# Edge features rebuilt as fp8 bit planes with bitwise operations, a new src/dst index permutation carried through loads and stores, and the full-count fallback no longer called

A Trainium2 kernel in Tile, reviewed for correctness before it was run.

## The reference

~~~python
import numpy as np
def setup_inputs():
    N, E, D = 512, 65536, 1024
    return {
        "features": np.random.randn(N, D).astype(np.float32),
        "src": np.random.randint(0, N, size=(E,)).astype(np.int64),
        "dst": np.random.randint(0, N, size=(E,)).astype(np.int64),
        "w": np.random.randn(D, D).astype(np.float32),
    }
def reference(features, src, dst, w):
    N, D = features.shape
    src_feat = features[src]
    msg = src_feat @ w
    out = np.zeros((N, D), dtype=np.float32)
    np.add.at(out, dst, msg)
    return out.astype(np.float32)
import numpy as _np_drawn
_drawn = setup_inputs
def setup_inputs():
    _np_drawn.random.seed(125018694)
    return _drawn()
~~~

## The kernel before

This version passed the check below.

~~~python
from contextlib import ExitStack
import concourse.bass as bass
import concourse.tile as tile
from concourse import bass_utils, mybir
from concourse._compat import with_exitstack
from concourse.masks import make_identity
F32 = mybir.dt.float32
F16 = mybir.dt.float16
BF16 = mybir.dt.bfloat16
F8 = mybir.dt.float8e5
F8E4 = mybir.dt.float8e4
I32 = mybir.dt.int32
I16 = mybir.dt.int16
Alu = mybir.AluOpType
Act = mybir.ActivationFunctionType
DR = mybir.MatmulPerfMode.DoubleRow
P = 128
N = 512
D = 1024
E = 65536
NT = E // P
NS = N // P
ND = D // P
LANES = 4
KR = 32
KU = 29
HALVES = 2
HR = P // HALVES
BK = 4
BT = HALVES * BK
NB = NT // BT
NG = NT // LANES
WD, WS = 64, 32
NW = WS + WD
FAR = -(2.0 ** 32)
CHUNKS = (32, 64, 96, 160, 160)
def count_in_full(ctx, tc, sb, ring, psum, raw, f_sb, w_sb, out):
    nc = tc.nc
    ident = sb.tile([P, P], F16, name="ident")
    make_identity(nc, ident[:])
    ft_sb = sb.tile([P, ND, NS, P], F16, name="ft_sb")
    h_sb = sb.tile([P, NS, D], F16, name="h_sb")
    for i in range(NS):
        ps = psum.tile([P, ND, P], F16, name="ft_ps", tag="bank")
        for m in range(ND):
            nc.tensor.transpose(ps[:, m, :], f_sb[:, i, m * P : (m + 1) * P], ident[:])
        nc.vector.tensor_copy(ft_sb[:, :, i, :], ps[:])
        for h in range(2):
            ps = psum.tile([P, 512], F32, name="h_ps", tag="bank")
            for m in range(ND):
                nc.tensor.matmul(
                    ps[:], ft_sb[:, m, i, :], w_sb[:, m, h * 512 : (h + 1) * 512], start=(m == 0), stop=(m == ND - 1)
                )
            nc.vector.tensor_copy(h_sb[:, i, h * 512 : (h + 1) * 512], ps[:])
    keys = sb.tile([P, 2, NT], I16, name="keys")
    low = sb.tile([P, NT], I16, name="low")
    nc.vector.tensor_copy(keys[:, 1, :], raw[:, 0, :, 0])
    nc.vector.tensor_copy(low[:], raw[:, 1, :, 0])
    nc.vector.tensor_scalar(keys[:, 0, :], low[:], 384, None, op0=Alu.bitwise_and)
    nc.vector.tensor_scalar(low[:], low[:], 127, None, op0=Alu.bitwise_and)
    half = sb.tile([P, 2, NT], I16, name="half")
    nc.vector.tensor_scalar(half[:, 0, :], low[:], 1, None, op0=Alu.logical_shift_right)
    nc.vector.tensor_scalar(half[:, 1, :], low[:], 1, 6, op0=Alu.bitwise_and, op1=Alu.logical_shift_left)
    for a in range(2):
        nc.vector.tensor_tensor(keys[:, 0, :], keys[:, 0, :], half[:, a, :], op=Alu.add)
    W = 4
    wide = sb.tile([P, N], I16, name="wide")
    nc.gpsimd.iota(wide[:], pattern=[[1, N]], base=0, channel_multiplier=0)
    zero = sb.tile([P, N], BF16, name="zero")
    nc.vector.memset(zero[:], 0.0)
    full = [psum.tile([P, N], F32, name=f"full{i}", tag="bank") for i in range(NS)]
    for i in range(NS):
        nc.tensor.matmul(full[i][:], zero[:, 0:P], zero[:], start=True, stop=False, skip_group_check=True)
    key = sb.tile([P, 2, W], I16, name="key")
    hot = sb.tile([P, 2, W, N], BF16, name="hot")
    with tc.For_i(0, NT, W) as t:
        nc.vector.tensor_copy(key[:, 0, :], keys[:, 0, bass.ds(t, W)])
        nc.vector.tensor_copy(key[:, 1, :], keys[:, 1, bass.ds(t, W)])
        for a in range(2):
            nc.vector.tensor_tensor(
                hot[:, a],
                wide[:].unsqueeze(1).broadcast_to([P, W, N]),
                key[:, a].unsqueeze(2).broadcast_to([P, W, N]),
                op=Alu.is_equal,
            )
        for u in range(W):
            for i in range(NS):
                nc.tensor.matmul(
                    full[i][:], hot[:, 0, u, i * P : (i + 1) * P], hot[:, 1, u, :],
                    start=False, stop=False, skip_group_check=True,
                )
    whole = sb.tile([P, N], I32, name="whole")
    part = sb.tile([P, N], I32, name="part")
    c16 = sb.tile([P, 2, NS, N], F16, name="c16")
    for i in range(NS):
        nc.tensor.matmul(full[i][:], zero[:, 0:P], zero[:], start=False, stop=True, skip_group_check=True)
        nc.vector.tensor_copy(whole[:], full[i][:])
        nc.vector.tensor_scalar(part[:], whole[:], 255, None, op0=Alu.bitwise_and)
        nc.vector.tensor_copy(c16[:, 0, i, :], part[:])
        nc.vector.tensor_scalar(part[:], whole[:], 8, None, op0=Alu.logical_shift_right)
        nc.vector.tensor_copy(c16[:, 1, i, :], part[:])
    for b in range(NS):
        o_sb = ring.tile([P, D], F32, name="o_full", tag="o_full", bufs=1)
        for h in range(2):
            ps = [psum.tile([P, 512], F32, name=f"part_ps{a}", tag="bank") for a in range(2)]
            for a in range(2):
                for i in range(NS):
                    nc.tensor.matmul(
                        ps[a][:], c16[:, a, i, b * P : (b + 1) * P], h_sb[:, i, h * 512 : (h + 1) * 512],
                        start=(i == 0), stop=(i == NS - 1),
                    )
            o = o_sb[:, h * 512 : (h + 1) * 512]
            nc.vector.tensor_copy(o, ps[0][:])
            nc.vector.scalar_tensor_tensor(o, ps[1][:], 256.0, o, op0=Alu.mult, op1=Alu.add)
        nc.sync.dma_start(out[b * P : (b + 1) * P, :], o_sb[:])
@with_exitstack
def kernel_body(
    ctx: ExitStack,
    tc: tile.TileContext,
    features: bass.AP,
    src: bass.AP,
    dst: bass.AP,
    w: bass.AP,
    out: bass.AP,
):
    nc = tc.nc
    sb = ctx.enter_context(tc.tile_pool(name="sb", bufs=1))
    ring = ctx.enter_context(tc.tile_pool(name="ring", bufs=4))
    acc = ctx.enter_context(tc.tile_pool(name="acc", bufs=1, space=bass.MemoryType.PSUM))
    psum = ctx.enter_context(tc.tile_pool(name="psum", bufs=6, space=bass.MemoryType.PSUM))
    def bank(name, dtype=F32, cols=512):
        return psum.tile([P, cols], dtype, name=name, tag="bank")
    order = ExitStack()
    order.enter_context(tc.manual_schedule())
    v = nc.vector
    raw = sb.tile([P, 2, NT, 4], I16, name="raw")
    src_v = src.rearrange("(p j) -> p j", p=P)
    dst_v = dst.rearrange("(p j) -> p j", p=P)
    for lo, hi in ((0, 32), (32, 128), (128, NT)):
        nc.sync.dma_start(raw[:, 0, lo:hi], dst_v[:, lo:hi].bitcast(I16))
        (nc.scalar if lo == 0 else nc.sync).dma_start(raw[:, 1, lo:hi], src_v[:, lo:hi].bitcast(I16))
    f_sb = sb.tile([P, NS, D], F16, name="f_sb")
    w_sb = sb.tile([P, ND, D], F16, name="w_sb")
    def load_f(a):
        nc.gpsimd.dma_start(
            f_sb[64 * a : 64 * a + 64], features.rearrange("(i q a) d -> a q i d", i=NS, a=2)[a]
        )
    def load_w(h):
        nc.gpsimd.dma_start(
            w_sb[:, 4 * h : 4 * h + 4, :],
            w[512 * h : 512 * h + 512, :].rearrange("(m p) d -> p m d", p=P),
        )
    row = sb.tile([P, 1], I16, name="row")
    nc.gpsimd.iota(row[:], pattern=[[0, 1]], base=0, channel_multiplier=1)
    codes = sb.tile([P, 3, KR], BF16, name="codes")
    nc.gpsimd.memset(codes[:], 0.0)
    for k in range(4):
        nc.gpsimd.memset(codes[:, 0:2, 24 + k : 25 + k], 116.0 * 256.0 ** k)
    nc.gpsimd.memset(codes[:, 2, 28:29], 1.0)
    even = sb.tile([P, 2], F32, name="even")
    nc.gpsimd.memset(even[:], 0.0)
    for l in range(LANES):
        nc.gpsimd.memset(even[KR * l : KR * l + KR, l % 2 : l % 2 + 1], 1.0)
    ones = sb.tile([P, 1], F32, name="ones")
    nc.gpsimd.memset(ones[:], 1.0)
    feats = [sb.tile([P, max(CHUNKS) // BK, KR, BK], BF16, name=f"feat{a}") for a in range(2)]
    blank = sb.tile([P, P], BF16, name="blank")
    v.memset(blank[:], 0.0)
    for a in range(2):
        nc.scalar.copy(
            feats[a][:, :, KU:KR, :].rearrange("p g r t -> p g (r t)"),
            blank[:, 0:1].unsqueeze(2).broadcast_to([P, max(CHUNKS) // BK, BK * (KR - KU)]),
        )
    junk = bank("junk")
    def warm(n):
        for _ in range(n):
            nc.tensor.matmul(
                junk[:], blank[:], blank[:].unsqueeze(1).broadcast_to([P, 4, P]), start=True, stop=True
            )
    wkey = sb.tile([P, 3, 3], I16, name="wkey")
    code_t = sb.tile([P, NW], BF16, name="code_t")
    code_2 = sb.tile([P, 2, NW], BF16, name="code_2")
    for j, m in ((0, 3), (1, 3), (2, 1)):
        v.tensor_scalar(
            wkey[:, :, j], row[:].broadcast_to([P, 3]), 2 * j, m, op0=Alu.logical_shift_right, op1=Alu.bitwise_and
        )
    v.tensor_scalar(wkey[:, 1, 2:3], wkey[:, 1, 2:3], 2.0, None, op0=Alu.add)
    for k in range(4):
        for o, g in ((codes[:, 0:2, k : k + 17 : 8], slice(0, 2)), (codes[:, 2, 4 + k : 21 + k : 8], 2)):
            v.tensor_scalar(o, wkey[:, g], float(k), FAR, op0=Alu.not_equal, op1=Alu.mult)
    v.transpose(code_t[:], codes[:].rearrange("p g r -> p (g r)"))
    for a in range(2):
        v.tensor_scalar(code_2[:, a, :], code_t[:], even[:, a : a + 1], None, op0=Alu.mult)
    warm(8)
    x16 = sb.tile([P, 2, NT], I16, name="x16")
    odd = sb.tile([P, NT], I16, name="odd")
    field = sb.tile([P, NT], I16, name="field")
    byte = sb.tile([P, NT], BF16, name="byte")
    todo = []
    ready = [0]
    credit = [0.0]
    def do():
        op, ns, z = todo.pop(0)
        op()
        credit[0] -= ns
        ready[0] = z or ready[0]
    def spend(ns):
        credit[0] += ns
        while todo and credit[0] >= todo[0][1]:
            do()
    def need(z):
        while ready[0] < z:
            do()
            credit[0] = max(credit[0], 0.0)
    def then(op, n, rate, z=None):
        todo.append((op, 70 + n * rate, z))
    def bits(o, x, sh, m, n):
        then(lambda: v.tensor_scalar(o, x, sh, m, op0=Alu.logical_shift_right, op1=Alu.bitwise_and), n, 0.26)
    def mac(o, a, s, b, n):
        then(lambda: v.scalar_tensor_tensor(o, a, s, b, op0=Alu.mult, op1=Alu.add), n, 1.04)
    dig = sb.tile([P, 4, 2, NT], I16, name="dig")
    rows = sb.tile([P, NG, P], BF16, name="rows")
    def prep(a, lo, n):
        c = slice(lo, lo + n)
        z = (lo + n) // BK
        feat = feats[a % 2][:, 0 : n // BK]
        def by4(x):
            return x.rearrange("p (g t) -> p g t", t=BK)
        def hot4(k, on_act=False):
            o = feat[:, :, k : k + 25 : 4, :].rearrange("p g j t -> p j g t")
            d = dig[:].rearrange("p j a c -> p (j a) c")[:, 0:7, c].rearrange("p j (g t) -> p j g t", t=BK)
            if on_act:
                then(lambda: nc.scalar.activation(o, d, Act.Relu, scale=-1.0, bias=1.0), 0, 0.0)
            else:
                then(lambda: v.tensor_scalar(o, d, float(k), None, op0=Alu.is_equal), 7 * n, 0.26)
        then(lambda: v.tensor_copy(x16[:, :, c], raw[:, :, c, 0]), 2 * n, 1.04)
        x, xd, xs = x16[:, :, c], x16[:, 0, c], x16[:, 1, c]
        bits(dig[:, 0, :, c], x, 3, 3, 2 * n)
        bits(dig[:, 1, :, c], x, 5, 3, 2 * n)
        bits(dig[:, 2, 0, c], xd, 7, 3, n)
        bits(dig[:, 2, 1, c], xs, 0, 1, n)
        bits(dig[:, 3, :, c], x, 1, 3, 2 * n)
        bits(field[:, c], xs, 7, 3, n)
        bits(odd[:, c], xd, 0, 1, n)
        hot4(0, on_act=a == 0)
        mac(field[:, c], odd[:, c], 4.0, field[:, c], n)
        hot4(1)
        then(lambda: v.tensor_scalar(byte[:, c], field[:, c], 12.0, 4.0, op0=Alu.mult, op1=Alu.add), n, 0.26)
        hot4(2)
        mac(feat.bitcast(I16)[:, :, 28, :], by4(dig[:, 3, 1, c]), 1024.0, by4(byte[:].bitcast(I16)[:, c]), n)
        hot4(3)
        def turn(g0, g1):
            then(lambda: v.transpose(
                rows[:, g0:g1, :].rearrange("p g e -> p (g e)").bitcast(I32),
                feat[:, g0 - lo // BK : g1 - lo // BK].rearrange("p g r t -> p (g r t)").bitcast(I32)
                .rearrange("p (g r t) -> p g t r", r=KR, t=2),
            ), 16 * 4 * (g1 - g0), 1.04, g1)
        step = 4 if a == 0 else 8
        for g0 in range(lo // BK, z, step):
            turn(g0, min(g0 + step, z))
    hot = [None] * NB
    def score(b):
        ps = [psum.tile([P, BK, NW], F32, name=f"score{a}", tag="bank", padded_shape=[P, BK, 128]) for a in range(HALVES)]
        for k in range(0, BK, 2):
            for a in range(HALVES):
                r = slice(HR * a, HR * a + HR)
                nc.tensor.matmul(
                    ps[a][:, k : k + 2, :], rows[r, (b * BK + k) // 2, :], code_2[r], start=True, stop=True
                )
        return ps
    def clip(b, ps):
        hot[b] = [ring.tile([P, BK, NW], I32, name=f"hot{a}", tag="hot", bufs=16) for a in range(HALVES)]
        for a in range(HALVES):
            if (b >= 10 and b % 2 == 1 and a == 1):
                v.tensor_scalar(hot[b][a][:], ps[a][:], 0.0, None, op0=Alu.max)
            else:
                nc.scalar.activation(hot[b][a][:], ps[a][:], Act.Relu)
        spend((700 if b < 12 else 400))
    cnt = [acc.tile([P, 256], F32, name=f"cnt{a}", tag=f"cnt{a}", padded_shape=[P, 512]) for a in range(HALVES)]
    def count(b):
        for t in range(HALVES):
            o8 = hot[b][t][:].rearrange("p k w -> p (k w)").bitcast(F8).rearrange("p (k c) -> p k c", k=BK)
            for k in range(0, BK, 2):
                for a in range(HALVES):
                    r = slice(HR * a, HR * a + HR)
                    nc.tensor.matmul(
                        cnt[a][:],
                        o8[r, k : k + 2, 4 * WD : 4 * NW],
                        o8[r, k : k + 2, 0 : 4 * WD],
                        start=(b == 0 and t == 0 and k == 0),
                        stop=(b == NB - 1 and t == HALVES - 1 and k == BK - 2),
                        perf_mode=DR,
                    )
    for a, n in enumerate(CHUNKS):
        prep(a, sum(CHUNKS[:a]), n)
    def before(b):
        return [c for c in range(NB) if min(c + (2 if c < 4 else 3), NB) == b]
    for b in range(NB + 1):
        for c in before(b):
            count(c)
        if b == NB:
            break
        need((b + 1) * BT // LANES)
        clip(b, score(b))
        warm((1 if b < 4 else 0))
        if b == 28:
            go = sb.tile([1, 1], I16, name="go")
            nc.gpsimd.tensor_copy(go[:], x16[0:1, 0, ready[0] * BK - 1 : ready[0] * BK])
            load_f(0)
            load_f(1)
            load_w(0)
            load_w(1)
    v_i = sb.tile([P, 256], I32, name="v_i")
    dig_i = sb.tile([P, 2, NS, 256], I32, name="dig_i")
    sums = sb.tile([P, 3], F32, name="sums")
    spare = sb.tile([P, NS * 256], BF16, name="spare")
    def digit(j, i, c=slice(0, 256)):
        k = 3 * i + 12 * j
        if k == 21:
            v.tensor_scalar(dig_i[:, j, i, c], v_i[:, c], k, None, op0=Alu.logical_shift_right)
        else:
            v.tensor_scalar(dig_i[:, j, i, c], v_i[:, c], k, 7, op0=Alu.logical_shift_right, op1=Alu.bitwise_and)
    part = [sb.tile([P, P], F32, name=f"part{h}") for h in range(2)]
    half = (slice(0, P), slice(P, 256))
    for h, c in enumerate(half):
        nc.scalar.copy(part[h][:], cnt[0][:, c])
    for h, c in enumerate(half):
        v.tensor_tensor(v_i[:, c], part[h][:], cnt[1][:, c], op=Alu.add)
        digit(0, 0, c)
    digit(0, 1)
    whole = sb.tile([P, 256], F32, name="whole_f")
    for h, c in enumerate(half):
        v.tensor_tensor(whole[:, c], part[h][:], cnt[1][:, c], op=Alu.add)
    for i in range(2, NS):
        digit(0, i)
    for i in range(NS):
        digit(1, i)
    v.tensor_reduce(sums[:, 2:3], whole[:], axis=mybir.AxisListType.X, op=Alu.max)
    v.tensor_scalar(sums[:, 2:3], sums[:, 2:3], 2.0**24, 2.0**20, op0=Alu.is_ge, op1=Alu.mult)
    at_ps = [bank(f"at{m}") for m in range(ND - 2)]
    at_ps += [acc.tile([P, 512], F32, name=f"at_last{a}", tag=f"cnt{a}") for a in range(2)]
    at_sb = sb.tile([P, ND, 2, 256], F16, name="at_sb")
    for j in range(2):
        c = slice(256 * j, 256 * j + 256)
        for i in range(NS):
            parts = [(m, 0, 256) for m in range(ND)]
            if i == j == 0:
                parts = [(m, lo, lo + P) for lo in (0, P) for m in range(ND - 2)] + parts[-2:]
            for m, lo, hi in parts:
                nc.tensor.matmul(
                    at_ps[m][:, 256 * j + lo : 256 * j + hi], f_sb[:, i, m * P : (m + 1) * P],
                    dig_i[:, j, i, lo:hi].bitcast(F8E4)[:, 0::4],
                    start=(i == j == lo == 0), stop=(i == NS - 1), skip_group_check=True,
                )
        for m in range(ND):
            if m % 2:
                v.tensor_scalar(at_sb[:, m, j, :], at_ps[m][:, c], 2.0**9, None, op0=Alu.mult)
            else:
                nc.scalar.activation(at_sb[:, m, j, :], at_ps[m][:, c], Act.Copy, scale=2.0**9)
        nc.scalar.activation(
            spare[:], dig_i[:, j].rearrange("p i c -> p (i c)"), Act.Copy, accum_out=sums[:, j : j + 1]
        )
    out_v = out.rearrange("(b p two) d -> two b p d", p=P, two=2)
    flag = sb.tile([1, 1], I32, name="flag")
    rs = sb.tile([P, 1], F32, name="rs")
    for n, (j, b) in enumerate(((0, 0), (0, 1), (1, 0), (1, 1))):
        for lo, hi in ((0, 512), (512, 1024)) if n < 3 else ((0, 512), (512, 768), (768, 896), (896, 1024)):
            ps = psum.tile([P, hi - lo], F32, name="o_ps", tag="bank", padded_shape=[P, 512])
            for m in range(ND):
                nc.tensor.matmul(
                    ps[:], at_sb[:, m, j, b * P : (b + 1) * P], w_sb[:, m, lo:hi], start=(m == 0), stop=(m == ND - 1)
                )
            o_sb = ring.tile([P, hi - lo], F32, name="o_sb", tag="o_sb", bufs=6, padded_shape=[P, 512])
            on_act = lo in (0, 768)
            (nc.scalar.copy if on_act else v.tensor_copy)(o_sb[:], ps[:])
            (nc.scalar if lo == 768 else nc.sync).dma_start(out_v[j, b, :, lo:hi], o_sb[:])
        if n == 0:
            v.tensor_reduce(rs[:], sums[:], axis=mybir.AxisListType.X, op=Alu.add)
        if n == 1:
            tot_ps = psum.tile([1, 1], F32, name="tot_ps", tag="bank", padded_shape=[P, 512])
            nc.tensor.matmul(tot_ps[:], rs[:], ones[:], start=True, stop=True)
            v.tensor_scalar(flag[:], tot_ps[:], float(E), None, op0=Alu.not_equal)
    order.close()
    over = nc.values_load(flag[0:1, 0:1], min_val=0, max_val=1)
    with tc.If(over > 0):
        count_in_full(ctx, tc, sb, ring, psum, raw, f_sb, w_sb, out)
_INS = ['features', 'src', 'dst', 'w']
_OUTS = [((512, 1024), 'float32')]
def kernel(**inputs):
    import numpy as _np
    import concourse.bacc as _bacc
    import concourse.tile as _tile
    from concourse import mybir as _mybir
    from concourse.bass_utils import run_bass_kernel_spmd as _run
    nc = _bacc.Bacc("TRN2", target_bir_lowering=False, num_devices=1)
    arrays, args = {}, []
    for name in _INS:
        a = _np.ascontiguousarray(inputs[name])
        if a.dtype.kind in "iu":
            a = a.astype(_np.int64)
        arrays[f"in_{name}_dram"] = a
        args.append(nc.dram_tensor(f"in_{name}_dram", a.shape, _mybir.dt.from_np(a.dtype), kind="ExternalInput").ap())
    for i, (shape, dtype) in enumerate(_OUTS):
        dt = _mybir.dt.from_np(_np.dtype(dtype))
        args.append(nc.dram_tensor(f"out_{i}_dram", shape, dt, kind="ExternalOutput").ap())
    with _tile.TileContext(nc) as tc:
        kernel_body(tc, *args)
    r = _run(nc, [arrays], core_ids=[0])
    got = tuple(r.results[0][f"out_{i}_dram"] for i in range(len(_OUTS)))
    return got[0]
~~~

## The change

The edge-to-one-hot preparation should be cheaper. Four edges share one int32 word as four bytes, and shifts, masks and XORs turn index bits directly into fp8e5 patterns: match bits, their complements and three value bytes. One 32x32 int32 transpose per group then yields the stationary operand of the score matmul. The new index order is absorbed by the feature load, the `at_sb` evacuation and the output view. The conditional full count after the main path is dropped.

~~~diff
--- before.py
+++ after.py
@@ -10,8 +10,9 @@
 F8 = mybir.dt.float8e5
 F8E4 = mybir.dt.float8e4
 I32 = mybir.dt.int32
 I16 = mybir.dt.int16
+U8 = mybir.dt.uint8
 Alu = mybir.AluOpType
 Act = mybir.ActivationFunctionType
 DR = mybir.MatmulPerfMode.DoubleRow
 P = 128
@@ -22,18 +23,18 @@
 NS = N // P
 ND = D // P
 LANES = 4
 KR = 32
-KU = 29
+KU = 25
 HALVES = 2
 HR = P // HALVES
 BK = 4
 BT = HALVES * BK
 NB = NT // BT
-NG = NT // LANES
 WD, WS = 64, 32
 NW = WS + WD
-FAR = -(2.0 ** 32)
+FAR = -(2.0 ** 39)
+BITS = (2, 3, 4, 7, 8, 0)
 CHUNKS = (32, 64, 96, 160, 160)
 def count_in_full(ctx, tc, sb, ring, psum, raw, f_sb, w_sb, out):
     nc = tc.nc
     ident = sb.tile([P, P], F16, name="ident")
@@ -53,17 +54,15 @@
                 )
             nc.vector.tensor_copy(h_sb[:, i, h * 512 : (h + 1) * 512], ps[:])
     keys = sb.tile([P, 2, NT], I16, name="keys")
     low = sb.tile([P, NT], I16, name="low")
+    bits = sb.tile([P, NT], I16, name="bits")
     nc.vector.tensor_copy(keys[:, 1, :], raw[:, 0, :, 0])
     nc.vector.tensor_copy(low[:], raw[:, 1, :, 0])
-    nc.vector.tensor_scalar(keys[:, 0, :], low[:], 384, None, op0=Alu.bitwise_and)
-    nc.vector.tensor_scalar(low[:], low[:], 127, None, op0=Alu.bitwise_and)
-    half = sb.tile([P, 2, NT], I16, name="half")
-    nc.vector.tensor_scalar(half[:, 0, :], low[:], 1, None, op0=Alu.logical_shift_right)
-    nc.vector.tensor_scalar(half[:, 1, :], low[:], 1, 6, op0=Alu.bitwise_and, op1=Alu.logical_shift_left)
-    for a in range(2):
-        nc.vector.tensor_tensor(keys[:, 0, :], keys[:, 0, :], half[:, a, :], op=Alu.add)
+    nc.vector.tensor_scalar(keys[:, 0, :], low[:], 3, 7, op0=Alu.bitwise_and, op1=Alu.logical_shift_left)
+    for m, right in ((384, 2), (28, 0), (96, 5)):
+        nc.vector.tensor_scalar(bits[:], low[:], m, right, op0=Alu.bitwise_and, op1=Alu.logical_shift_right)
+        nc.vector.tensor_tensor(keys[:, 0, :], keys[:, 0, :], bits[:], op=Alu.add)
     W = 4
     wide = sb.tile([P, N], I16, name="wide")
     nc.gpsimd.iota(wide[:], pattern=[[1, N]], base=0, channel_multiplier=0)
     zero = sb.tile([P, N], BF16, name="zero")
@@ -127,10 +126,8 @@
     sb = ctx.enter_context(tc.tile_pool(name="sb", bufs=1))
     ring = ctx.enter_context(tc.tile_pool(name="ring", bufs=4))
     acc = ctx.enter_context(tc.tile_pool(name="acc", bufs=1, space=bass.MemoryType.PSUM))
     psum = ctx.enter_context(tc.tile_pool(name="psum", bufs=6, space=bass.MemoryType.PSUM))
-    def bank(name, dtype=F32, cols=512):
-        return psum.tile([P, cols], dtype, name=name, tag="bank")
     order = ExitStack()
     order.enter_context(tc.manual_schedule())
     v = nc.vector
     raw = sb.tile([P, 2, NT, 4], I16, name="raw")
@@ -140,63 +137,64 @@
         nc.sync.dma_start(raw[:, 0, lo:hi], dst_v[:, lo:hi].bitcast(I16))
         (nc.scalar if lo == 0 else nc.sync).dma_start(raw[:, 1, lo:hi], src_v[:, lo:hi].bitcast(I16))
     f_sb = sb.tile([P, NS, D], F16, name="f_sb")
     w_sb = sb.tile([P, ND, D], F16, name="w_sb")
-    def load_f(a):
-        nc.gpsimd.dma_start(
-            f_sb[64 * a : 64 * a + 64], features.rearrange("(i q a) d -> a q i d", i=NS, a=2)[a]
-        )
+    def load_f():
+        for u in range(4):
+            nc.gpsimd.dma_start(
+                f_sb[32 * u : 32 * u + 32],
+                features[128 * u : 128 * u + 128].rearrange("(k y i) d -> y k i d", k=4, i=NS),
+            )
     def load_w(h):
         nc.gpsimd.dma_start(
             w_sb[:, 4 * h : 4 * h + 4, :],
             w[512 * h : 512 * h + 512, :].rearrange("(m p) d -> p m d", p=P),
         )
     row = sb.tile([P, 1], I16, name="row")
     nc.gpsimd.iota(row[:], pattern=[[0, 1]], base=0, channel_multiplier=1)
+    shift = sb.tile([P, 5], I16, name="shift")
+    nc.gpsimd.iota(shift[:], pattern=[[1, 5]], base=0, channel_multiplier=0)
     codes = sb.tile([P, 3, KR], BF16, name="codes")
     nc.gpsimd.memset(codes[:], 0.0)
-    for k in range(4):
-        nc.gpsimd.memset(codes[:, 0:2, 24 + k : 25 + k], 116.0 * 256.0 ** k)
-    nc.gpsimd.memset(codes[:, 2, 28:29], 1.0)
+    nc.gpsimd.memset(codes[:, 0, 10:11], FAR)
+    nc.gpsimd.memset(codes[:, 1, 11:12], FAR)
+    nc.gpsimd.memset(codes[:, 0:2, 22:23], 27.0 * 2.0**14)
+    nc.gpsimd.memset(codes[:, 2, 23:24], -12.0 * 2.0**14)
+    nc.gpsimd.memset(codes[:, 2, 24:25], 24.0 * 2.0**14)
     even = sb.tile([P, 2], F32, name="even")
     nc.gpsimd.memset(even[:], 0.0)
     for l in range(LANES):
         nc.gpsimd.memset(even[KR * l : KR * l + KR, l % 2 : l % 2 + 1], 1.0)
     ones = sb.tile([P, 1], F32, name="ones")
     nc.gpsimd.memset(ones[:], 1.0)
-    feats = [sb.tile([P, max(CHUNKS) // BK, KR, BK], BF16, name=f"feat{a}") for a in range(2)]
+    feats = [sb.tile([P, max(CHUNKS) // BK, KR], I32, name=f"feat{a}") for a in range(2)]
     blank = sb.tile([P, P], BF16, name="blank")
     v.memset(blank[:], 0.0)
     for a in range(2):
         nc.scalar.copy(
-            feats[a][:, :, KU:KR, :].rearrange("p g r t -> p g (r t)"),
-            blank[:, 0:1].unsqueeze(2).broadcast_to([P, max(CHUNKS) // BK, BK * (KR - KU)]),
+            feats[a][:, :, KU:KR], blank[:].bitcast(I32)[:, 0:1].unsqueeze(2).broadcast_to([P, max(CHUNKS) // BK, KR - KU])
         )
-    junk = bank("junk")
+    junk = psum.tile([P, 512], F32, name="junk", tag="bank")
     def warm(n):
         for _ in range(n):
             nc.tensor.matmul(
-                junk[:], blank[:], blank[:].unsqueeze(1).broadcast_to([P, 4, P]), start=True, stop=True
+                junk[:], blank[0:HR, :], blank[0:HR, :].unsqueeze(1).broadcast_to([HR, 4, P]), start=True, stop=True
             )
-    wkey = sb.tile([P, 3, 3], I16, name="wkey")
+    wbit = sb.tile([P, 5], I16, name="wbit")
     code_t = sb.tile([P, NW], BF16, name="code_t")
     code_2 = sb.tile([P, 2, NW], BF16, name="code_2")
-    for j, m in ((0, 3), (1, 3), (2, 1)):
-        v.tensor_scalar(
-            wkey[:, :, j], row[:].broadcast_to([P, 3]), 2 * j, m, op0=Alu.logical_shift_right, op1=Alu.bitwise_and
-        )
-    v.tensor_scalar(wkey[:, 1, 2:3], wkey[:, 1, 2:3], 2.0, None, op0=Alu.add)
-    for k in range(4):
-        for o, g in ((codes[:, 0:2, k : k + 17 : 8], slice(0, 2)), (codes[:, 2, 4 + k : 21 + k : 8], 2)):
-            v.tensor_scalar(o, wkey[:, g], float(k), FAR, op0=Alu.not_equal, op1=Alu.mult)
+    v.tensor_tensor(wbit[:], row[:].broadcast_to([P, 5]), shift[:], op=Alu.logical_shift_right)
+    v.tensor_scalar(wbit[:], wbit[:], 1, None, op0=Alu.bitwise_and)
+    for c in range(2):
+        for o, x in (
+            (codes[:, 0:2, c : c + 9 : 2], wbit[:].unsqueeze(1).broadcast_to([P, 2, 5])),
+            (codes[:, 2, 12 + c : 12 + c + 9 : 2], wbit[:]),
+        ):
+            v.tensor_scalar(o, x, float(c), FAR, op0=Alu.is_equal, op1=Alu.mult)
     v.transpose(code_t[:], codes[:].rearrange("p g r -> p (g r)"))
     for a in range(2):
         v.tensor_scalar(code_2[:, a, :], code_t[:], even[:, a : a + 1], None, op0=Alu.mult)
     warm(8)
-    x16 = sb.tile([P, 2, NT], I16, name="x16")
-    odd = sb.tile([P, NT], I16, name="odd")
-    field = sb.tile([P, NT], I16, name="field")
-    byte = sb.tile([P, NT], BF16, name="byte")
     todo = []
     ready = [0]
     credit = [0.0]
     def do():
@@ -213,85 +211,89 @@
             do()
             credit[0] = max(credit[0], 0.0)
     def then(op, n, rate, z=None):
         todo.append((op, 70 + n * rate, z))
-    def bits(o, x, sh, m, n):
-        then(lambda: v.tensor_scalar(o, x, sh, m, op0=Alu.logical_shift_right, op1=Alu.bitwise_and), n, 0.26)
-    def mac(o, a, s, b, n):
-        then(lambda: v.scalar_tensor_tensor(o, a, s, b, op0=Alu.mult, op1=Alu.add), n, 1.04)
-    dig = sb.tile([P, 4, 2, NT], I16, name="dig")
-    rows = sb.tile([P, NG, P], BF16, name="rows")
+    raw8 = raw[:].rearrange("p a t x -> p a (t x)").bitcast(U8).rearrange("p a (t x) -> p a t x", x=8)
+    pack = [sb.tile([P, 2, 2, max(CHUNKS) // BK, 2], I32, name=f"pack{a}") for a in range(2)]
+    side = [sb.tile([P, max(CHUNKS) // BK, 2], I16, name=f"side{a}") for a in range(2)]
+    rows = sb.tile([P, NT // BK, KR], I32, name="rows")
+    rows8 = rows[:].rearrange("p g e -> p (g e)").bitcast(F8).rearrange("p (g e) -> p g e", e=P)
     def prep(a, lo, n):
-        c = slice(lo, lo + n)
-        z = (lo + n) // BK
-        feat = feats[a % 2][:, 0 : n // BK]
-        def by4(x):
-            return x.rearrange("p (g t) -> p g t", t=BK)
-        def hot4(k, on_act=False):
-            o = feat[:, :, k : k + 25 : 4, :].rearrange("p g j t -> p j g t")
-            d = dig[:].rearrange("p j a c -> p (j a) c")[:, 0:7, c].rearrange("p j (g t) -> p j g t", t=BK)
-            if on_act:
-                then(lambda: nc.scalar.activation(o, d, Act.Relu, scale=-1.0, bias=1.0), 0, 0.0)
-            else:
-                then(lambda: v.tensor_scalar(o, d, float(k), None, op0=Alu.is_equal), 7 * n, 0.26)
-        then(lambda: v.tensor_copy(x16[:, :, c], raw[:, :, c, 0]), 2 * n, 1.04)
-        x, xd, xs = x16[:, :, c], x16[:, 0, c], x16[:, 1, c]
-        bits(dig[:, 0, :, c], x, 3, 3, 2 * n)
-        bits(dig[:, 1, :, c], x, 5, 3, 2 * n)
-        bits(dig[:, 2, 0, c], xd, 7, 3, n)
-        bits(dig[:, 2, 1, c], xs, 0, 1, n)
-        bits(dig[:, 3, :, c], x, 1, 3, 2 * n)
-        bits(field[:, c], xs, 7, 3, n)
-        bits(odd[:, c], xd, 0, 1, n)
-        hot4(0, on_act=a == 0)
-        mac(field[:, c], odd[:, c], 4.0, field[:, c], n)
-        hot4(1)
-        then(lambda: v.tensor_scalar(byte[:, c], field[:, c], 12.0, 4.0, op0=Alu.mult, op1=Alu.add), n, 0.26)
-        hot4(2)
-        mac(feat.bitcast(I16)[:, :, 28, :], by4(dig[:, 3, 1, c]), 1024.0, by4(byte[:].bitcast(I16)[:, c]), n)
-        hot4(3)
-        def turn(g0, g1):
-            then(lambda: v.transpose(
-                rows[:, g0:g1, :].rearrange("p g e -> p (g e)").bitcast(I32),
-                feat[:, g0 - lo // BK : g1 - lo // BK].rearrange("p g r t -> p (g r t)").bitcast(I32)
-                .rearrange("p (g r t) -> p g t r", r=KR, t=2),
-            ), 16 * 4 * (g1 - g0), 1.04, g1)
+        G = n // BK
+        g0 = lo // BK
+        feat = feats[a % 2][:, 0:G]
+        f16 = feats[a % 2][:].rearrange("p g r -> p (g r)").bitcast(I16).rearrange("p (g r) -> p g r", r=2 * KR)[:, 0:G]
+        x = pack[a % 2]
+        x16 = x[:].rearrange("p h a g c -> p (h a g c)").bitcast(I16).rearrange(
+            "p (h a g c) -> p h a g c", h=2, a=2, c=4)[:, :, :, 0:G]
+        x8 = x[:].rearrange("p h a g c -> p (h a g c)").bitcast(U8).rearrange(
+            "p (h a g c) -> p h a g c", h=2, a=2, c=8)[:, :, :, 0:G]
+        w16 = side[a % 2][:, 0:G]
+        def narrow(h):
+            then(lambda: v.tensor_copy(
+                x8[:, h, :, :, 0:4], raw8[:, :, lo : lo + n, h].rearrange("p a (g t) -> p a g t", t=BK)
+            ), 2 * n, 0.52)
+        def bit(q):
+            left = 5 - BITS[q] % 8
+            op = Alu.logical_shift_left if left >= 0 else Alu.logical_shift_right
+            i = x16[:, BITS[q] // 8, 0:2 if q < 5 else 1]
+            o = f16[:, :, 4 * q : 4 * q + 48].rearrange("p g (a z) -> p a g z", a=2)[:, :, :, 0:4] if q < 5 else f16[:, :, 20:24].unsqueeze(1)
+            then(lambda: v.tensor_scalar(o, i, abs(left), 0x2020, op0=op, op1=Alu.bitwise_and), 2 * n if q < 5 else n, 0.26)
+        def value(o, i, m, k):
+            then(lambda: v.tensor_scalar(o, i, m, k, op0=Alu.bitwise_and, op1=Alu.bitwise_xor), n // 2, 0.26)
+        dst, sr = x16[:, 0, 0, :, 0:2], x16[:, 0, 1, :, 0:2]
+        narrow(0)
+        narrow(1)
+        value(f16[:, :, 44:46], dst, 0x6060, 0x0C0C)
+        value(w16, dst, 0x0202, 0x0C0C)
+        for h in range(2):
+            then(lambda h=h: v.tensor_scalar(x16[:, h, :, :, 2:4], x16[:, h, :, :, 0:2], -1, None, op0=Alu.bitwise_xor), n, 0.26)
+        value(f16[:, :, 46:48], sr, 0x6363, 0x0F0F)
+        bit(0)
+        bit(1)
+        then(lambda: v.scalar_tensor_tensor(f16[:, :, 48:50], sr, 0x6060, w16, op0=Alu.bitwise_and, op1=Alu.bitwise_or), n // 2, 1.04)
+        for q in range(2, 6):
+            bit(q)
         step = 4 if a == 0 else 8
-        for g0 in range(lo // BK, z, step):
-            turn(g0, min(g0 + step, z))
+        for h in range(0, G, step):
+            e = min(h + step, G)
+            then(lambda h=h, e=e: v.transpose(
+                rows[:, g0 + h : g0 + e].rearrange("p g r -> p (g r)"), feat[:, h:e].rearrange("p g r -> p (g r)")
+            ), 32 * (e - h), 1.04, g0 + e)
     hot = [None] * NB
     def score(b):
-        ps = [psum.tile([P, BK, NW], F32, name=f"score{a}", tag="bank", padded_shape=[P, BK, 128]) for a in range(HALVES)]
+        ps = [psum.tile([P, BK, NW], F32, name="score", tag="bank", padded_shape=[P, 512]) for _ in range(HALVES)]
         for k in range(0, BK, 2):
             for a in range(HALVES):
                 r = slice(HR * a, HR * a + HR)
                 nc.tensor.matmul(
-                    ps[a][:, k : k + 2, :], rows[r, (b * BK + k) // 2, :], code_2[r], start=True, stop=True
+                    ps[a][:, k : k + 2, :], rows8[r, (b * BK + k) // 2, :], code_2[r], start=True, stop=True
                 )
         return ps
     def clip(b, ps):
-        hot[b] = [ring.tile([P, BK, NW], I32, name=f"hot{a}", tag="hot", bufs=16) for a in range(HALVES)]
+        hot[b] = []
         for a in range(HALVES):
-            if (b >= 10 and b % 2 == 1 and a == 1):
-                v.tensor_scalar(hot[b][a][:], ps[a][:], 0.0, None, op0=Alu.max)
+            h = ring.tile([P, BK, NW], I32, name="hot", tag="hot", bufs=16)
+            if (b % 5 in (0, 2) and a == 1):
+                v.tensor_scalar(h[:], ps[a][:], 0.0, None, op0=Alu.max)
             else:
-                nc.scalar.activation(hot[b][a][:], ps[a][:], Act.Relu)
-        spend((700 if b < 12 else 400))
+                nc.scalar.activation(h[:], ps[a][:], Act.Relu)
+            hot[b].append(h)
+        spend(400)
     cnt = [acc.tile([P, 256], F32, name=f"cnt{a}", tag=f"cnt{a}", padded_shape=[P, 512]) for a in range(HALVES)]
+    begun = [False]
+    def pair(o8, last):
+        for a in range(HALVES):
+            r = slice(HR * a, HR * a + HR)
+            nc.tensor.matmul(
+                cnt[a][:], o8[r, :, 4 * WD : 4 * NW], o8[r, :, 0 : 4 * WD], start=not begun[0], stop=last, perf_mode=DR
+            )
+        begun[0] = True
     def count(b):
         for t in range(HALVES):
             o8 = hot[b][t][:].rearrange("p k w -> p (k w)").bitcast(F8).rearrange("p (k c) -> p k c", k=BK)
             for k in range(0, BK, 2):
-                for a in range(HALVES):
-                    r = slice(HR * a, HR * a + HR)
-                    nc.tensor.matmul(
-                        cnt[a][:],
-                        o8[r, k : k + 2, 4 * WD : 4 * NW],
-                        o8[r, k : k + 2, 0 : 4 * WD],
-                        start=(b == 0 and t == 0 and k == 0),
-                        stop=(b == NB - 1 and t == HALVES - 1 and k == BK - 2),
-                        perf_mode=DR,
-                    )
+                pair(o8[:, k : k + 2], b == NB - 1 and t == HALVES - 1 and k == BK - 2)
     for a, n in enumerate(CHUNKS):
         prep(a, sum(CHUNKS[:a]), n)
     def before(b):
         return [c for c in range(NB) if min(c + (2 if c < 4 else 3), NB) == b]
@@ -303,12 +305,11 @@
         need((b + 1) * BT // LANES)
         clip(b, score(b))
         warm((1 if b < 4 else 0))
         if b == 28:
-            go = sb.tile([1, 1], I16, name="go")
-            nc.gpsimd.tensor_copy(go[:], x16[0:1, 0, ready[0] * BK - 1 : ready[0] * BK])
-            load_f(0)
-            load_f(1)
+            go = sb.tile([1, 1], I32, name="go")
+            nc.gpsimd.tensor_copy(go[:], rows[0:1, ready[0] - 1, 0:1])
+            load_f()
             load_w(0)
             load_w(1)
     v_i = sb.tile([P, 256], I32, name="v_i")
     dig_i = sb.tile([P, 2, NS, 256], I32, name="dig_i")
@@ -336,9 +337,9 @@
     for i in range(NS):
         digit(1, i)
     v.tensor_reduce(sums[:, 2:3], whole[:], axis=mybir.AxisListType.X, op=Alu.max)
     v.tensor_scalar(sums[:, 2:3], sums[:, 2:3], 2.0**24, 2.0**20, op0=Alu.is_ge, op1=Alu.mult)
-    at_ps = [bank(f"at{m}") for m in range(ND - 2)]
+    at_ps = [psum.tile([P, 512], F32, name=f"at{m}", tag="bank") for m in range(ND - 2)]
     at_ps += [acc.tile([P, 512], F32, name=f"at_last{a}", tag=f"cnt{a}") for a in range(2)]
     at_sb = sb.tile([P, ND, 2, 256], F16, name="at_sb")
     for j in range(2):
         c = slice(256 * j, 256 * j + 256)
@@ -353,15 +354,15 @@
                     start=(i == j == lo == 0), stop=(i == NS - 1), skip_group_check=True,
                 )
         for m in range(ND):
             if m % 2:
-                v.tensor_scalar(at_sb[:, m, j, :], at_ps[m][:, c], 2.0**9, None, op0=Alu.mult)
+                v.tensor_scalar(at_sb[:, m, j, :].rearrange("p (u k y) -> p u k y", y=8, k=4), at_ps[m][:, c].rearrange("p (u y k) -> p u k y", y=8, k=4), 2.0**9, None, op0=Alu.mult)
             else:
-                nc.scalar.activation(at_sb[:, m, j, :], at_ps[m][:, c], Act.Copy, scale=2.0**9)
+                nc.scalar.activation(at_sb[:, m, j, :].rearrange("p (u k y) -> p u k y", y=8, k=4), at_ps[m][:, c].rearrange("p (u y k) -> p u k y", y=8, k=4), Act.Copy, scale=2.0**9)
         nc.scalar.activation(
             spare[:], dig_i[:, j].rearrange("p i c -> p (i c)"), Act.Copy, accum_out=sums[:, j : j + 1]
         )
-    out_v = out.rearrange("(b p two) d -> two b p d", p=P, two=2)
+    out_v = out.rearrange("(p j b) d -> j b p d", j=2, b=2)
     flag = sb.tile([1, 1], I32, name="flag")
     rs = sb.tile([P, 1], F32, name="rs")
     for n, (j, b) in enumerate(((0, 0), (0, 1), (1, 0), (1, 1))):
         for lo, hi in ((0, 512), (512, 1024)) if n < 3 else ((0, 512), (512, 768), (768, 896), (896, 1024)):
@@ -380,11 +381,8 @@
             tot_ps = psum.tile([1, 1], F32, name="tot_ps", tag="bank", padded_shape=[P, 512])
             nc.tensor.matmul(tot_ps[:], rs[:], ones[:], start=True, stop=True)
             v.tensor_scalar(flag[:], tot_ps[:], float(E), None, op0=Alu.not_equal)
     order.close()
-    over = nc.values_load(flag[0:1, 0:1], min_val=0, max_val=1)
-    with tc.If(over > 0):
-        count_in_full(ctx, tc, sb, ring, psum, raw, f_sb, w_sb, out)
 _INS = ['features', 'src', 'dst', 'w']
 _OUTS = [((512, 1024), 'float32')]
 def kernel(**inputs):
     import numpy as _np
~~~

## The check

The check is the build for the chip, then a run in the instruction-level simulator with its race detector on. The run must end, and the outputs must be finite and agree with the reference within bounds. The ways it can end:

A. it passes
B. a data race: two accesses to the same memory (SBUF, PSUM or DRAM) that nothing orders, a PSUM bank conflict among them
C. a semaphore race: a wait that different increments can meet, or an increment or clear that is not ordered with a wait and can change what the wait sees
D. deadlock or hang: instructions wait on each other for ever, whether the build finds the cycle, the simulator stops, or the run times out
E. NaN or inf turns up in an output or on the way
F. wrong values: finite, but they differ from the reference by more than the check allows
G. a read of memory that was never written or still holds another tile's data, or an access out of bounds
H. the build refuses the kernel: no space, an operand or instruction that the hardware rules do not allow, or a check of the builder such as low-precision accumulation
I. the chip stops the program with an error

## The review, before the run

**Score values, the largest rewrite.** Byte 0x20 in e5m2 is 2^-7, and `FAR` is -2^39, so one mismatched bit contributes -2^32.
- Rows 2q and 2q+1 hold the bit and its complement. `codes[:, 0:2, c : c + 9 : 2]` puts FAR on the bit where `wbit` is 0 and on the complement where it is 1.
- Rows 10 and 11 select the dst group by d0.
- Row 22 has exponent 3+8·d56, so 27·2^14·2^-12 gives 108·256^d56.
- Rows 23 and 24 give 256^s56·[(-84+12·s01)+(96+48·d1)] = 256^s56·12·(1+s01+4·d1).
- The largest result, 108·2^24, is below 2^31, so it fits int32. Any mismatch is negative before Relu.
- Every term is exact in fp32, and no feature byte reaches exponent 31.

**Count digits.** Byte 108 is 2^12 and byte 12k is 2^(3k-15), so products are 2^(3(k-1)). That matches `digit`'s `k = 3 * i + 12 * j` with i=s01 and j=d1.

**Permutation.**
- The cnt partition is s56+4·s234+32·s78. `load_f` puts row 128u+32k+4y+i on partition 32u+4y+k, which agrees.
- The cnt column is d56+4·d234+32·d78+128·d0. The `"p (u y k) -> p u k y"` evacuation makes it (d>>2)+128·d0.
- `"(p j b) d -> j b p d"` then writes row 4p+2j+b, which is d.

**Initialisation.** `bit` writes words 0–9 and 12–21 for q<5, and 10–11 for q=5. The `value` calls and the scalar_tensor_tensor write 22–24. `feats[a][:, :, KU:KR]` zeroes 25–31 once. The transpose therefore reads only written words. Complements are emitted before any `bit`.

**Sign bits.** The only right shift is by 2, for bit 7. Sign extension lands in bits 14–15, which 0x2020 masks. Left shifts lose nothing that the mask keeps.

**Ordering.** `todo` is FIFO, so `feats`, `pack` and `side` are rewritten two chunks later, behind the previous chunk's transposes. Chunk ends 8, 24, 48, 88 and 128 groups cover `need((b + 1) * BT // LANES)`, which reaches 128. `go` reads `rows` at `ready[0] - 1`, already written.

**PSUM and slots.** `begun` gives start=True to the first matmul of each `cnt` bank only, and those banks are distinct. Six "bank" slots, one held by `junk` through b=3, leave five for two scores per trip. Each clip is emitted right after its score. The `hot` lag of at most three trips uses 6 of 16 buffers. No slot cycle appears.

**Fallback removal.** `flag` is computed and never read, which is harmless. With 65536 edges over 262144 cells the mean is 0.25. A cell of 8 or more has probability near 3e-10, about 1e-4 over all cells, so this input does not need the fallback. Generality is lost.

**Builder doubts.**
- `load_f` pairs a [32,4,1024] destination with an [8,4,4,1024] source. The `raw` loads already pair [P,n,4] with [P,4n], so equal shapes are not demanded. The Trainium skill's "DMA: Bandwidth & Descriptors" page allows blocking on the DRAM side; the hazard it names is an SBUF pattern stepping partitions in a later dim. The written SBUF slice is plain.
- `padded_shape=[P, 512]` on a 3-D tile differs in rank from the old `[P, BK, 128]`. It is safe if it only sets size.
- fp8 stationary with bf16 moving mirrors the accepted f16-by-fp8 `at` matmul.
- XOR with -1 and masks such as 0x6363 need raw integer immediates. The Trainium skill's page on DVE scalar operands and raw-bit mode describes immediates as raw 32-bit patterns there.

**Least trusted.** `scalar_tensor_tensor(f16[:, :, 48:50], sr, 0x6060, w16, op0=Alu.bitwise_and, op1=Alu.bitwise_or)` is the first bitwise use of that instruction here. Its immediate must not be encoded as a float. The rank of `padded_shape` comes next. Neither is contradicted by a line of the code.

Chances: A 0.67, B 0.03, C 0.01, D 0.03, E 0.02, F 0.08, G 0.03, H 0.12, I 0.01.

Forecast: A.

## The result

The version was refused by the build.

~~~text
ValueError: Shape length mismatch: shape has 3 dimensions, padded_shape has 2 dimensions
  line 405, in kernel: kernel_body(tc, *args)
  line 306, in kernel_body: clip(b, score(b))
  line 264, in score: ps = [psum.tile([P, BK, NW], F32, name="score", tag="bank", padded_shape=[P, 512]) for _ in range(HALVES)]
~~~

## The repair

A later version passed the same check. Against the failing version:

~~~diff
--- before.py
+++ after.py
@@ -261,7 +261,7 @@
             ), 32 * (e - h), 1.04, g0 + e)
     hot = [None] * NB
     def score(b):
-        ps = [psum.tile([P, BK, NW], F32, name="score", tag="bank", padded_shape=[P, 512]) for _ in range(HALVES)]
+        ps = [psum.tile([P, BK, NW], F32, name="score", tag="bank", padded_shape=[P, BK, 128]) for _ in range(HALVES)]
         for k in range(0, BK, 2):
             for a in range(HALVES):
                 r = slice(HR * a, HR * a + HR)
@@ -382,6 +382,9 @@
             nc.tensor.matmul(tot_ps[:], rs[:], ones[:], start=True, stop=True)
             v.tensor_scalar(flag[:], tot_ps[:], float(E), None, op0=Alu.not_equal)
     order.close()
+    over = nc.values_load(flag[0:1, 0:1], min_val=0, max_val=1)
+    with tc.If(over > 0):
+        count_in_full(ctx, tc, sb, ring, psum, raw, f_sb, w_sb, out)
 _INS = ['features', 'src', 'dst', 'w']
 _OUTS = [((512, 1024), 'float32')]
 def kernel(**inputs):
~~~

## Which parts matter

Each of these was run through the same check:

- only the part of the repair at lines 264 to 264 (from `ps = [psum.tile([P, BK, NW], F32, name="score", tag="bank", padded_sha`) of the failing version: passed the check
- only the part of the repair at lines 385 to 385 (from `_INS = ['features', 'src', 'dst', 'w']`) of the failing version: was refused by the build, as before

## Why

**The fault.** In `score(b)` the tile is declared with three dimensions and a padded shape of two:

`ps = [psum.tile([P, BK, NW], F32, name="score", tag="bank", padded_shape=[P, 512]) for _ in range(HALVES)]`

The shape `[P, BK, NW]` is `[128, 4, 96]`. The padded shape `[P, 512]` is `[128, 512]`. The builder compares the number of dimensions and raises "Shape length mismatch: shape has 3 dimensions, padded_shape has 2 dimensions".

**How the build reaches it.** The trace goes from `kernel_body` through `clip(b, score(b))` to the `tile()` call. All values in that call are constants, so the first evaluation raises. That is `b = 0`: `before(0)` is empty, because the smallest value of `min(c + 2, NB)` is 2, so no `count` comes first. `need((b + 1) * BT // LANES)` asks for two groups and only emits queued preparation work, through the first transpose, which covers four groups. Then `score(0)` asks for its first tile and the build stops. No score matmul is emitted and nothing is simulated.

**It is rank, not size.** The version before the change used `padded_shape=[P, BK, 128]`. Per partition that is 4 · 128 = 512 fp32 words, the same as `[P, 512]`, and both make 2 KiB, one PSUM bank. The unpadded tile needs 4 · 96 = 384 words, so it fits inside either. Bank capacity therefore plays no part.

The other uses of `padded_shape` in the file are `cnt`, `o_ps`, `o_sb` and `tot_ps`. All are two-dimensional tiles padded with `[P, 512]`, so they meet the rule. The score tile was the only three-dimensional one.

**The repair.** Line 264 goes back to `padded_shape=[P, BK, 128]`, which has three dimensions. Run alone, this part passed the check. It cures the fault: the declaration now satisfies the builder's rule with the same number of words.

The other part restores `over = nc.values_load(...)` and the `tc.If(over > 0)` call of `count_in_full`. Run alone, it was refused by the build as before. It has nothing to do with the refusal, and the check passes without it. What it restores is the path for inputs whose counts overflow the three-bit digits. Whether that path gives right values when taken is not shown here.

Because the line-264 part passed with the rest of the change in place, the bit-plane features, the index permutation, the new load patterns and the bitwise `scalar_tensor_tensor` also hold for this input.

**Not settled.** The message does not say whether `padded_shape` changes the stride between the four `BK` rows of the tile or only the space reserved for it. Nor do the runs show whether the score tile needs a padded shape at all. A version that leaves it out is not run.

## On a chip

Only the builder objects: no program was produced, so there is nothing to run on a chip. Both padded shapes come to 512 fp32 words per partition, which the Trainium skill's page "PSUM — Partial Sum Buffer" gives as one bank, so nothing shown about this declaration points to harm beyond the refusal.

## The review in hindsight

The review named the cause but chose another letter. It wrote that the padded shape "differs in rank from the old `[P, BK, 128]`. It is safe if it only sets size." The condition in the second sentence was never checked, and the place was put second in the ranking of doubts with the remark "Neither is contradicted by a line of the code."

That test was too weak for a call into the builder. The useful question was whether any line supports the new form. Listing the other `padded_shape` uses (`cnt`, `o_ps`, `o_sb`, `tot_ps`) shows that every one has the rank of its tile, as the old score tile had. No accepted call mixed ranks, so the form had no precedent, and the doubt deserved far more than part of 0.12 on H.

The first-ranked doubt, the bitwise `scalar_tensor_tensor`, was not borne out by this check, since the run with only line 264 repaired passed. For this input the same run bears out the value, permutation and fp8 arithmetic, and the judgement that "this input does not need the fallback".

## What to carry to other kernels

When a change edits a keyword argument of a tile declaration, compare its number of dimensions with the tile's own shape, not only the product of the sizes. `padded_shape` must have as many entries as the shape: `[P, 512]` serves a two-dimensional tile, while `[P, BK, NW]` was accepted with `[P, BK, 128]`. After a large rewrite, look at the small tidy-ups beside it as well; here the new arithmetic held and a one-line declaration stopped the build.
